# A change to a kernel

A Trainium2 kernel in Tile. Each change is traced through the code before it is run; then its result is given, and at the end why.

## The inputs

From the reference program:

~~~python
D_MODEL = 2048
BATCH = 1
SEQ = 512
DEPTH = 1
ATTN_WIDTH = D_MODEL // 2
HEAD_DIM_ATTN = 128
N_HEADS_ATTN = ATTN_WIDTH // HEAD_DIM_ATTN
DILATION_PATTERNS = ((128, 1), (512, 4), (2048, 16))
RET_WIDTH = D_MODEL // 2
N_HEADS_RET = 4
RET_V_DIM = RET_WIDTH // N_HEADS_RET
RET_QK_DIM = RET_V_DIM // 2
RET_CHUNK = 128
MIX_WIDTH = ATTN_WIDTH + RET_WIDTH
IN_SPLIT_SIZES = (ATTN_WIDTH, ATTN_WIDTH, ATTN_WIDTH, ATTN_WIDTH,
                  N_HEADS_RET * RET_QK_DIM, N_HEADS_RET * RET_QK_DIM, RET_WIDTH, RET_WIDTH)
IN_PROJ_WIDTH = sum(IN_SPLIT_SIZES)
IN_SPLIT_IDX = tuple(int(i) for i in np.cumsum(IN_SPLIT_SIZES)[:-1])
NORM_EPS = 1e-6
MASK_VALUE = -1e30
kernel_name = "hybrid_dilated_attn_retention_encoder"
_drawn_inputs = setup_inputs
def setup_inputs(seed: int = 0) -> dict:
    key = jax.random.key(seed)
    ks = jax.random.split(key, 10)
    f32 = jnp.float32
    x = jax.random.normal(ks[0], (BATCH, SEQ, D_MODEL), f32)
    c = jax.random.normal(ks[1], (BATCH, D_MODEL), f32)
    norm_gain = 1.0 + 0.02 * jax.random.normal(ks[2], (DEPTH, D_MODEL), f32)
    w_ada = 0.5 * D_MODEL ** -0.5 * jax.random.normal(ks[3], (DEPTH, D_MODEL, 3 * D_MODEL), f32)
    b_ada = 0.02 * jax.random.normal(ks[4], (DEPTH, 3 * D_MODEL), f32)
    w_in = D_MODEL ** -0.5 * jax.random.normal(ks[5], (DEPTH, D_MODEL, IN_PROJ_WIDTH), f32)
    w_out = MIX_WIDTH ** -0.5 * jax.random.normal(ks[6], (DEPTH, MIX_WIDTH, D_MODEL), f32)
    gamma = 1.0 - jnp.exp2(-5.0 - jnp.arange(N_HEADS_RET, dtype=f32))
    base_logit = jnp.log(gamma) - jnp.log1p(-gamma)
    ret_decay_logit_f = base_logit[None] + 0.1 * jax.random.normal(ks[7], (DEPTH, N_HEADS_RET), f32)
    ret_decay_logit_b = base_logit[None] + 0.1 * jax.random.normal(ks[8], (DEPTH, N_HEADS_RET), f32)
    final_gain = 1.0 + 0.02 * jax.random.normal(ks[9], (D_MODEL,), f32)
    return {"x": x, "c": c, "norm_gain": norm_gain, "w_ada": w_ada, "b_ada": b_ada,
            "w_in": w_in, "w_out": w_out, "ret_decay_logit_f": ret_decay_logit_f,
            "ret_decay_logit_b": ret_decay_logit_b, "final_gain": final_gain}
def setup_inputs(seed=0):
    import zlib
    import numpy as np
    out = dict(_drawn_inputs(seed))
    spreads = {}
    factors = {'norm_gain': 8.0, 'b_ada': 3.662, 'final_gain': 2.789}
    for name, (base, spread) in spreads.items():
        noise = np.random.default_rng([zlib.crc32(name.encode()), seed]).standard_normal(out[name].shape)
        drawn = base * np.exp(spread * noise) if base else spread * noise
        out[name] = __import__('jax').numpy.asarray(drawn.astype(out[name].dtype))
    for name, factor in factors.items():
        out[name] = (out[name] * factor).astype(out[name].dtype)
    return out
~~~

## The kernel

This version passes the check below. Parts that the changes do not touch are left out, as marked.

~~~python
import math
from contextlib import ExitStack
import concourse.bass as bass
import concourse.tile as tile
from concourse import mybir
from concourse.masks import make_identity
from concourse._compat import with_exitstack
F32 = mybir.dt.float32
F32R = mybir.dt.float32r
I32 = mybir.dt.int32
AF = mybir.ActivationFunctionType
ALU = mybir.AluOpType
AX = mybir.AxisListType
PSUM = bass.MemoryType.PSUM
P = 128
D = 2048
S = 512
NT = S // P
NK = D // P
HD = 128
N_HEADS_A = 8
RET_V = 256
EPS = 1e-6
SLOPES = [2.0 ** (-8.0 * (h + 1.0) / N_HEADS_A) for h in range(N_HEADS_A)]
SCALE = HD ** -0.5
MASK = -1e30
TW = 2 * S - P
OFF = S - P
OFF_QA, OFF_KA, OFF_VA, OFF_ZA = 0, 1024, 2048, 3072
OFF_QR, OFF_KR, OFF_VR, OFF_ZR = 4096, 4608, 5120, 6144
UC = 256
CHUNKS = [1, 2, 2, 3, 4, 4]
N_PERSIST = 2
ADA_SPAN = 0.65
TAB_SPAN = 16
WARM = 9
WARM2 = 1
LATE_AT = 7, 8
LAG = 3
RAW, WB, LOOK, LEAD, EB, YB = 3, 3, 2, 4, 1, 22
GR = 2
GATE_RATE = 0.9
N_FIRST = 13
AR = 3
@with_exitstack
def trunk_kernel(ctx, tc, x, c, norm_gain, w_ada, b_ada, w_in, w_out, dec_f, dec_b, final_gain, out):
    nc = tc.nc
    x2, o2 = x[0], out[0]
    wi, wo, wa = w_in[0], w_out[0], w_ada[0]
    const = ctx.enter_context(tc.tile_pool(name="const", bufs=1))
    wp = ctx.enter_context(tc.tile_pool(name="wp", bufs=2))
    psP = ctx.enter_context(tc.tile_pool(name="psP", bufs=4, space=PSUM))
    psA = ctx.enter_context(tc.tile_pool(name="psA", bufs=3, space=PSUM))
    psM = ctx.enter_context(tc.tile_pool(name="psM", bufs=1, space=PSUM))
    small = ctx.enter_context(tc.tile_pool(name="small", bufs=8))
    def bank(pool, nm):
        return pool.tile([P, 512], F32, tag="b", name=nm)
    turn = [0]
    def bank4(nm):
        turn[0] += 1
        return bank(psA if turn[0] % 4 else psM, nm)
    def f32(ap):
        return ap.bitcast(F32)
    def raw_tile():
        return wp.tile([P, 1024], F32, tag="raw", name="raw", bufs=RAW)
    def rsqrt_mean(dst, ss, inv_n, n):
        ms = small.tile([P, 4], F32, tag="ms", name="ms")
        nc.vector.tensor_scalar(ms[:, :n], ss, inv_n, EPS, op0=ALU.mult, op1=ALU.add)
        nc.gpsimd.tensor_tensor(dst, ms[:, :n], mhalf[:, :n], op=ALU.pow)
    def mm3(o, lh, ll, rh, rl, start, stop, swap=False):
        nc.tensor.matmul(o, lh, rh, start=start, stop=False, skip_group_check=True)
        for a, b in ((ll, rh), (lh, rl)) if swap else ((lh, rl), (ll, rh)):
            nc.tensor.matmul(o, a, b, start=False, stop=stop and b is (rl if swap else rh), skip_group_check=True)
    c_row = const.tile([NK, P], F32, name="c_row")
    hp_scope = ExitStack()
    hp = hp_scope.enter_context(tc.tile_pool(name="hp", bufs=1, side="right"))
    hh = [hp.tile([P, S], F32R, name=f"hh{k}") for k in range(NK)]
    groups = [range(sum(CHUNKS[:i]), sum(CHUNKS[: i + 1])) for i in range(len(CHUNKS))]
    xt_tiles = {i: hp.tile([P, len(g), S], F32, tag=f"g{i}", name=f"xT{i}") for i, g in enumerate(groups) if i}
    xT = {k: xt_tiles[i][:, k - groups[i][0], :] for i in xt_tiles for k in groups[i]}
    hl = [None] * NK
    xn_scope = ExitStack()
    aap = xn_scope.enter_context(tc.tile_pool(name="aap", bufs=2, side="right"))
    x_scope = ExitStack()
    xp = x_scope.enter_context(tc.tile_pool(name="xp", bufs=1, side="right"))
    raw0 = []
    bg_row = const.tile([48, P], F32, name="bg_row")
    for n in range(4):
        raw = aap.tile([P, 1024], F32, tag="araw" if n < AR else "aacc", name="araw", bufs=AR if n < AR else None)
        rv = raw.rearrange("p (a b f) -> p a b f", a=4, b=2)
        for b in range(2):
            nc.sync.dma_start(
                rv[:, :, b],
                wa[n * 4 * P : (n + 1) * 4 * P, b * D : b * D + P].rearrange("(a p) f -> p a f", p=P),
            )
            if n + b == 0:
                nc.sync.dma_start(c_row, c.rearrange("b (k p) -> (b k) p", p=P))
        raw0.append(rv)
        if n == 1:
            nc.sync.dma_start(bg_row[0:32, :], b_ada[:, 0 : 2 * D].rearrange("b (k p) -> (b k) p", p=P))
            nc.sync.dma_start(bg_row[32:48, :], norm_gain.rearrange("b (k p) -> (b k) p", p=P))
    ssx = const.tile([P, NT, 2], F32, name="ssx")
    rsx = const.tile([P, NT], F32, name="rsx")
    xn = []
    for t in range(NT):
        xt = xp.tile([P, D], F32, name=f"xt{t}")
        for h in range(2):
            hs = slice(h * 1024, (h + 1) * 1024)
            nc.sync.dma_start(xt[:, hs], x2[t * P : (t + 1) * P, hs])
        xn.append(xt)
    ident = const.tile([P, P], F32, name="ident")
    make_identity(nc, ident)
    ones = const.tile([P, P], F32, name="ones")
    nc.gpsimd.memset(ones, 1.0)
    mhalf = const.tile([P, 4], F32, name="mhalf")
    nc.gpsimd.memset(mhalf, -0.5)
    mln2 = const.tile([P, 1], F32, name="mln2")
    nc.gpsimd.memset(mln2, -math.log(2.0))
    ps0 = bank(psM, "ps0")
    nc.tensor.transpose(ps0[:, 0:NK], c_row, ident[0:NK, 0:NK])
    ct = const.tile([P, NK], F32, name="ct")
    ce = const.tile([P, NK], F32, name="ce")
# ... lines 123 to 126 left out
    av = const.tile([P, NK], F32, name="av")
    sv = const.tile([P, NK], F32, name="sv")
    md = const.tile([P, 2 * NK], F32, name="md")
    pin = tc.keep_in_program_order
    marks = {}
    def after(ins, ref):
        tc.add_manual_dep(
            ins.ins,
            ref.ins.name,
            mybir.DependencyInfo(mybir.DependencyClass.NoSync, mybir.DependencyReason.DATA),
            reason="after",
        )
    def make_h(k, nk, k_first):
        tmp = aap.tile([P, S], F32, tag="ht", name="ht", bufs=4)
        a, b = av[:, k : k + 1], sv[:, k : k + 1]
        nc.scalar.activation(hh[k], xT[k], AF.Identity, scale=a, bias=b)
        if k_first == 1:
            nc.vector.tensor_scalar(tmp, xT[k], a, b, op0=ALU.mult, op1=ALU.add)
        else:
            nc.scalar.activation(tmp, xT[k], AF.Identity, scale=a, bias=b)
        tmps[k] = tmp
    def make_hl(k, nk, k_first):
        if k == k_first:
            i = [g[0] for g in groups].index(k)
            new = hp.tile([P, nk, S], F32R, tag=f"g{i}", name=f"hl{k}")
            for j in range(nk):
                hl[k + j] = new[:, j, :]
        nc.vector.tensor_tensor(hl[k], tmps[k], f32(hh[k]), op=ALU.subtract)
    tmps = {}
    def h_pieces(k0, nk):
        return [(lambda f=f, k=k: f(k, nk, k0)) for f in (make_h, make_hl) for k in range(k0, k0 + nk)]
    def ada_pieces(k0, nk):
        n = nk * P
        acc = aap.tile([P, 2, 4 * P], F32, tag="aacc", name="aacc")
        npc = max(1, 1024 // (2 * n))
        raws = {}
        def load(kr):
            raw = aap.tile([P, 1024], F32, tag="araw", name="araw", bufs=AR)
            rv = raw[:, : npc * 2 * n].rearrange("p (a b f) -> p a b f", a=npc, b=2)
            src = wa[kr * P : (kr + npc) * P, 0 : 2 * D].rearrange(
                "(a p) (b f) -> p a b f", p=P, b=2
            )[:, :, :, k0 * P : k0 * P + n]
            if npc == 1:
                nc.sync.dma_start(rv[:, 0], src[:, 0])
            else:
                for b in range(2):
                    nc.sync.dma_start(rv[:, :, b], src[:, :, b])
            raws[kr] = rv
# ... lines 175 to 188 left out
        def sums():
# ... lines 190 to 203 left out
            for b in range(2):
# ... lines 205 to 210 left out
                for j in range(nk):
                    junk = aap.tile([P, P], F32, tag="junk", name="junk")
# ... lines 213 to 220 left out
        def step(i):
            if i >= AR:
                add(krs[i - AR])
            if i < len(krs):
                load(krs[i])
        return (
            [(lambda i=i: step(i)) for i in range(len(krs) + AR)]
            + [sums]
            + h_pieces(k0, nk)
        )
    nc.tensor.transpose(ps0[:, 64:112], bg_row, ident[0:48, 0:48])
    bg = const.tile([P, 48], F32, name="bg")
    nc.vector.tensor_copy(bg, ps0[:, 64:112])
    nc.vector.tensor_scalar_add(bg[:, 16:32], bg[:, 16:32], 1.0)
    acc0 = [aap.tile([P, 2 * P], F32, tag="acc0", name="acc0") for _ in range(2)]
    for k in range(NK):
        rv, c1 = raw0[k // 4][:, k % 4], ct[:, k : k + 1]
        if k < 2:
            nc.vector.tensor_scalar_mul(acc0[k], rv, c1)
        else:
            nc.vector.scalar_tensor_tensor(acc0[k % 2], rv, c1, acc0[k % 2], op0=ALU.mult, op1=ALU.add)
    rsb = aap.tile([P, S], F32, name="rsb", bufs=1)
    def sums0():
        psa = bank(psA, "psa")
        for i in range(2):
            for b in range(2):
                nc.tensor.matmul(
                    psa[:, b : b + 1], acc0[i][:, b * P : (b + 1) * P], ones[:, 0:1],
                    start=i + b == 0, stop=i == 1, skip_group_check=True,
                )
        return psa
    def shift_scale0(psa):
        nc.vector.tensor_tensor(sv[:, 0:1], psa[:, 0:1], bg[:, 0:1], op=ALU.add)
        nc.vector.tensor_tensor(av[:, 0:1], psa[:, 1:2], bg[:, NK : NK + 1], op=ALU.add)
        nc.vector.tensor_tensor(av[:, 0:1], av[:, 0:1], bg[:, 32:33], op=ALU.mult)
    def squares(t, h):
        sq = xp.tile([P, 1024], F32, tag="sq", name="sq")
        v = xn[t][:, h * 1024 : (h + 1) * 1024]
        marks["sq"] = pin(nc.scalar.activation(sq, v, AF.Square, accum_out=ssx[:, t, h : h + 1]))
    mss = {}
    def half_root(t):
        ms = mss[t] = small.tile([P, 2], F32, tag="ms2", name="ms2", bufs=2)
        pin(nc.vector.tensor_scalar(ms[:, 0:1], ssx[:, t, 0:1], 1.0 / D, EPS, op0=ALU.mult, op1=ALU.add))
    def roots(t):
        if t not in mss:
            half_root(t)
        ms = mss[t]
        pin(
            nc.vector.scalar_tensor_tensor(
                ms[:, 1:2], ssx[:, t, 1:2], 1.0 / D, ms[:, 0:1], op0=ALU.mult, op1=ALU.add
            )
        )
        nc.gpsimd.tensor_tensor(rsx[:, t : t + 1], ms[:, 1:2], mhalf[:, 0:1], op=ALU.pow)
    dgs = {}
    psbs = {}
    def diagonal(t):
        dg = dgs[t] = xp.tile([P, P], F32, tag="dg", name="dg", bufs=2)
        marks["dg"] = pin(nc.vector.tensor_scalar_mul(dg, ident, rsx[:, t : t + 1]))
    def spread(t):
        psb = bank(psA, "psb")[:, 0:P]
        pin(nc.tensor.matmul(psb, ones, dgs[t], start=True, stop=True))
        psbs[t] = psb
    def spread_out(t):
        pin(nc.vector.tensor_copy(rsb[:, t * P : (t + 1) * P], psbs[t]))
    psx = {}
    def turned(t, b):
        ps = psx[t, b] = bank(psP, "psx")
        for j in range(b == 0, 4):
            k = 4 * b + j
            pin(nc.tensor.transpose(ps[:, j * P : (j + 1) * P], xn[t][:, k * P : (k + 1) * P], ident))
    def turned_scaled(t, b):
        ps = psx[t, b] = bank(psP, "psx")
        for j in range(4):
            k = 4 * b + j
            pin(
                nc.tensor.matmul(
                    ps[:, j * P : (j + 1) * P], xn[t][:, k * P : (k + 1) * P], dgs[t], start=True, stop=True
                )
            )
    def pieces(b):
        for i, g in enumerate(groups):
            lo, hi = max(g[0], 4 * b), min(g[-1] + 1, 4 * b + 4)
            if i and lo < hi:
                yield i, g, lo, hi
    def evacuated(t, b):
        for i, g, lo, hi in pieces(b):
            dst = xt_tiles[i][:, lo - g[0] : hi - g[0], t * P : (t + 1) * P]
            src = psx[t, b][:, (lo - 4 * b) * P : (hi - 4 * b) * P].rearrange("p (k f) -> p k f", k=hi - lo)
            pin(nc.scalar.copy(dst, src))
    def scaled(t, b):
        rt = rsb[:, t * P : (t + 1) * P].rearrange("p (a f) -> p a f", a=1)
        for i, g, lo, hi in pieces(b):
            dst = xt_tiles[i][:, lo - g[0] : hi - g[0], t * P : (t + 1) * P]
            src = psx[t, b][:, (lo - 4 * b) * P : (hi - 4 * b) * P].rearrange("p (k f) -> p k f", k=hi - lo)
            pin(nc.vector.tensor_tensor(dst, src, rt.to_broadcast([P, hi - lo, P]), op=ALU.mult))
    def k0_part(t):
        o = psk3[:, 0:P] if t == 3 else psk[:, t * P : (t + 1) * P]
        pin(nc.tensor.matmul(o, xn[t][:, 0:P], dgs[t], start=True, stop=True))
    hl[0] = hp.tile([P, 1, S], F32R, tag="g0", name="hl0")[:, 0, :]
    tmp0 = aap.tile([P, S], F32, tag="ht", name="ht", bufs=4)
    def h0_sum(cols, src):
        a, b = av[:, 0:1], sv[:, 0:1]
        marks["hh"] = pin(nc.scalar.activation(hh[0][:, cols], src, AF.Identity, scale=a, bias=b))
        pin(nc.vector.tensor_scalar(tmp0[:, cols], src, a, b, op0=ALU.mult, op1=ALU.add))
    def h0_low(cols):
        marks["hl"] = pin(nc.vector.tensor_tensor(hl[0][:, cols], tmp0[:, cols], f32(hh[0][:, cols]), op=ALU.subtract))
    for _ in range(WARM):
        pin(nc.tensor.matmul(ps0[:, 128:256], ones, ident, start=True, stop=True))
    turned(0, 0)
    turned(0, 1)
    for _ in range(WARM2):
        pin(nc.tensor.matmul(ps0[:, 128:256], ones, ident, start=True, stop=True))
    turned(0, 3)
    for t in range(2):
        squares(t, 0)
        squares(t, 1)
    roots(0)
    psa = sums0()
    psk = bank(psA, "psk")
    diagonal(0)
    shift_scale0(psa)
    spread(0)
    k0_part(0)
    spread_out(0)
    for t in range(2):
        turned_scaled(t, 2)
        evacuated(t, 2)
        squares(t + 2, 0)
        squares(t + 2, 1)
        scaled(t, 0)
        turned(t + 1, 0)
        half_root(t + 1)
        scaled(t, 1)
        turned(t + 1, 1)
        roots(t + 1)
        scaled(t, 3)
        if t == 0:
            turned(1, 3)
        diagonal(t + 1)
        if t == 1:
            half_root(3)
        spread(t + 1)
        k0_part(t + 1)
        spread_out(t + 1)
    marks["conv1"] = [marks["sq"]]
    psk3 = bank(psM, "psk3")
    turned_scaled(2, 2)
    turned_scaled(2, 3)
    roots(3)
    scaled(2, 0)
    turned(3, 0)
    diagonal(3)
    marks["conv1"].append(marks["dg"])
    k0_part(3)
    A, B = slice(0, 3 * P), slice(3 * P, S)
    evacuated(2, 2)
    h0_sum(A, psk[:, A])
    scaled(2, 1)
    turned(3, 1)
    h0_sum(B, psk3[:, 0:P])
    h0_low(A)
    h0_low(B)
    spread(3)
    turned(3, 2)
    evacuated(2, 3)
    turned(3, 3)
    spread_out(3)
    scaled(3, 0)
    scaled(3, 1)
    late = [lambda b=b: scaled(3, b) for b in (2, 3)]
    x_scope.close()
    dlt = const.tile([P, TW], F32, name="dlt")
    lcn = const.tile([P, TW], F32, name="lcn")
    lg = const.tile([P, 8], F32, name="lg")
    nlg = const.tile([P, 8], F32, name="nlg")
    def table_pieces(scratch):
        V = nc.vector
# ... lines 398 to 400 left out
        def p0():
            nc.gpsimd.iota(ti, pattern=[[1, TW]], base=-OFF, channel_multiplier=-1)
            V.tensor_copy(dlt, ti)
            nc.scalar.activation(lcn, dlt, AF.Abs)
        def p1():
            V.tensor_single_scalar(t2, lcn, 256.0, op=ALU.is_le)
            V.tensor_single_scalar(lcn, lcn, 64.0, op=ALU.is_le)
        def p2():
            V.tensor_single_scalar(ti, ti, 15, op=ALU.bitwise_and)
            V.scalar_tensor_tensor(lcn, ti, 0.0, lcn, op0=ALU.is_equal, op1=ALU.add)
        def p3():
            V.tensor_single_scalar(ti, ti, 3, op=ALU.bitwise_and)
            V.scalar_tensor_tensor(t2, ti, 0.0, t2, op0=ALU.is_equal, op1=ALU.mult)
        def p4():
            V.tensor_tensor(lcn, lcn, t2, op=ALU.add)
            V.tensor_scalar(t2, lcn, 2.0, math.log(2.0), op0=ALU.is_equal, op1=ALU.mult)
        def p5():
            V.tensor_scalar(tf, lcn, 3.0, math.log(3.0), op0=ALU.is_equal, op1=ALU.mult)
            V.tensor_tensor(t2, t2, tf, op=ALU.add)
        def p6():
            V.tensor_scalar(tf, lcn, 0.0, MASK, op0=ALU.is_equal, op1=ALU.mult)
            V.tensor_tensor(lcn, t2, tf, op=ALU.add)
        def p7():
            dec = pools["w"].tile([P, 8], F32, name="dec")
            nc.sync.dma_start(dec[:, 0:4], dec_f[0:1, :].to_broadcast([P, 4]))
            nc.sync.dma_start(dec[:, 4:8], dec_b[0:1, :].to_broadcast([P, 4]))
            e8 = small.tile([P, 8], F32, tag="e8", name="e8", bufs=1)
            z8 = small.tile([P, 8], F32, tag="z8", name="z8", bufs=1)
            q8 = small.tile([P, 8], F32, tag="q8", name="q8", bufs=1)
# ... lines 430 to 444 left out
    yp = ctx.enter_context(tc.tile_pool(name="yp", bufs=YB))
    ytiles = [None] * NK
    def y_new(k):
        ytiles[k] = yp.tile([P, S], F32, tag="y", name=f"y{k}")
        return ytiles[k]
    queue = []
    pending = []
    hold_queue = False
    def conv(src, n):
        hi = wp.tile([P, 512], F32R, tag="whi", name="whi", bufs=WB)
        lo = wp.tile([P, 512], F32R, tag="wlo", name="wlo", bufs=WB)
# ... lines 456 to 459 left out
        c1 = nc.scalar.copy(dh, src)
# ... lines 461 to 473 left out
        def ld():
            if "raw" not in st:
                raw = raw_tile()
                rv = raw[:, : nk * m * UC].rearrange("p (k f) -> p k f", k=nk)
                nc.sync.dma_start(
                    rv,
                    wi[k0 * P : (k0 + nk) * P, lo_c : lo_c + m * UC].rearrange("(k p) f -> p k f", p=P),
                )
                st["raw"] = rv
        def cv(j):
            off = (c0s[j] - lo_c) // UC
            if nk == 1:
                if off // 2 not in st:
                    a, b = off // 2 * 512, min(off // 2 * 512 + 512, m * UC)
                    st[off // 2] = conv(st["raw"][:, 0, a:b], b - a)
                w = st[off // 2]
                o = off % 2 * UC
                return w[0][:, o : o + UC], w[1][:, o : o + UC]
            return conv(st["raw"][:, :, off * UC : (off + 1) * UC], nk * UC)
        return [(ld, lambda j=j: cv(j)) for j in range(m)]
    def run_queue():
        while queue:
            f = queue.pop(0)
            if f is None:
                return
            f()
    loaded = []
    def feed(item):
        if item is not None:
            if item["load"]:
                item["load"]()
            loaded.append(item)
        if len(loaded) > (LEAD if item is not None else 0):
            it = loaded.pop(0)
            pending.append((it, it["conv"]()))
        if len(pending) > (LOOK if item is not None else 0):
            flush_one()
    def flush_one():
        item, wt = pending.pop(0)
        item["mm"](wt)
        if not hold_queue:
            run_queue()
    def flush():
        while loaded or pending:
            feed(None)
    def unit_items(mode, c0, k0, nk, pss, start, stop, post, cvf=None):
        items = []
        hold = {}
# ... lines 522 to 524 left out
            def ld(a=a):
                m = min(4, nk - a)
                raw = raw_tile()
                nc.sync.dma_start(
                    raw[:, : m * UC].rearrange("p (k f) -> p k f", k=m),
                    wi[(k0 + a) * P : (k0 + a + m) * P, c0 : c0 + UC].rearrange(
                        "(k p) f -> p k f", p=P
                    ),
                )
                hold["raw", a] = raw
            def cv(a=a, kk=kk):
                return conv(hold["raw", a // 4 * 4][:, (a % 4) * UC : (a % 4 + len(kk)) * UC], len(kk) * UC)
# ... lines 537 to 564 left out
    cur = {}
    def split(hi, lo, src, scale=1.0):
        nc.scalar.activation(hi, src, AF.Copy, scale=scale)
        if scale == 1.0:
            nc.vector.tensor_tensor(lo, src, f32(hi), op=ALU.subtract)
        else:
            nc.vector.scalar_tensor_tensor(lo, src, scale, f32(hi), op0=ALU.mult, op1=ALU.subtract)
    def ev_split(key, scale, g):
        def ev(srcs):
            for i in range(2):
                h = pools["w"].tile([P, 512], F32R, tag=f"{key}h{i}", name=f"{key}h{i}", bufs=1)
                l = pools["w"].tile([P, 512], F32R, tag=f"{key}l{i}", name=f"{key}l{i}", bufs=1)
                split(h, l, srcs[i], scale)
                cur[f"{key}h{i}", g], cur[f"{key}l{i}", g] = h, l
        return ev
    spare = {}
    def ev_v(g, alt=False):
        def ev(srcs):
            if alt:
                if "v" not in spare:
                    spare["v"] = [yp.tile([P, 512], F32R, tag="y", name=f"vx{i}") for i in range(4)]
                h, l = spare["v"][:2], spare["v"][2:]
            else:
                h = [pools["w"].tile([P, 512], F32R, tag=f"vh{i}", name=f"vh{i}", bufs=1) for i in range(2)]
                l = [pools["w"].tile([P, 512], F32R, tag=f"vl{i}", name=f"vl{i}", bufs=1) for i in range(2)]
            for i in range(2):
                split(h[i], l[i], srcs[i])
            cur["vh", g], cur["vl", g] = h, l
        return ev
    def vpart(v, j, es=slice(0, UC)):
        return v[j // 2][:, j % 2 * UC : (j % 2 + 1) * UC][:, es]
    def ev_z(g, alt=False):
        def ev(srcs):
            if alt and "g" not in spare:
                spare["g"] = [yp.tile([P, 512], F32, tag="y", name=f"gx{i}") for i in range(2)]
            for i in range(2):
                if alt:
                    s = spare["g"][i]
                else:
                    s = pools["w"].tile([P, 512], F32, tag=f"g{i}", name=f"g{i}", bufs=1)
                e = pools["w"].tile([P, 512], F32, tag="e", name="e", bufs=EB)
# ... lines 606 to 612 left out
    def pair_units(g):
        return {
            "q": ("T", OFF_QA + g * UC, ev_split("q", SCALE, g)),
            "k": ("T", OFF_KA + g * UC, ev_split("k", 1.0, g)),
            "v": ("N", OFF_VA + g * UC, ev_v(g)),
            "z": ("T", OFF_ZA + g * UC, ev_z(g)),
        }
    def attention(hd, i2):
        st = {}
        def begin():
            for n in ("qh", "ql", "kh", "kl", "g"):
                st[n] = cur[f"{n}{i2}", hd // 2]
            st["vh"], st["vl"] = cur["vh", hd // 2], cur["vl", hd // 2]
            wk = pools["w"]
            ad = wk.tile([P, TW], F32, tag="tab", name="ad", bufs=1)
            nc.scalar.activation(ad, dlt, AF.Abs, scale=SLOPES[hd])
            nc.vector.tensor_tensor(ad, lcn, ad, op=ALU.subtract)
            st["ad"] = ad
            st["pth"] = wk.tile([P, NT, S], F32R, tag="pth", name="pth", bufs=1)
            st["ptl"] = wk.tile([P, NT, S], F32R, tag="ptl", name="ptl", bufs=1)
        def scores(tiles):
            wk = pools["w"]
            pts = []
            for i in tiles:
# ... lines 637 to 639 left out
                pt = wk.tile([P, S], F32, tag="p", name="pt", bufs=2)
                nm = small.tile([P, 1], F32, tag="nm", name="nm")
                den = small.tile([P, 1], F32, tag="den", name="den")
# ... lines 643 to 651 left out
        def trans():
            for i, (pt, den) in st["p"]:
                qs = slice(i * P, (i + 1) * P)
                tp_ = bank4("tp")
                for j in range(NT):
                    nc.tensor.transpose(tp_[:, j * P : (j + 1) * P], pt[:, j * P : (j + 1) * P], ident)
                tv = tp_.rearrange("p (j t) -> p j t", j=NT)
                nc.scalar.copy(st["pth"][:, :, qs], tv)
                nc.vector.tensor_tensor(
                    st["ptl"][:, :, qs], tv, f32(st["pth"][:, :, qs]), op=ALU.subtract
                )
        def pv():
            op = bank4("op")
            es = slice(i2 * P, (i2 + 1) * P)
            for j in range(NT):
                mm3(
                    op, vpart(st["vh"], j, es), vpart(st["vl"], j, es),
                    st["pth"][:, j, :], st["ptl"][:, j, :], j == 0, j == NT - 1,
                )
            nc.vector.tensor_tensor(y_new(hd), op, st["g"], op=ALU.mult)
# ... lines 672 to 675 left out
    def retention(r, i2):
        st = {}
        def begin():
# ... lines 679 to 682 left out
            dt = wk.tile([P, TW], F32, tag="tab", name="dt", bufs=1)
# ... lines 684 to 690 left out
            st["pth"] = wk.tile([P, NT, S], F32R, tag="pth", name="pth", bufs=1)
            st["ptl"] = wk.tile([P, NT, S], F32R, tag="ptl", name="ptl", bufs=1)
            st["ss"] = small.tile([P, 4], F32, tag="ss", name="ss")
            st["ops"] = []
        def scores(tiles):
            wk = pools["w"]
            for j in tiles:
                js = slice(j * P, (j + 1) * P)
                sp = bank4("sp")
                mm3(sp, st["kh"][:, js], st["kl"][:, js], st["qh"], st["ql"], True, True)
                pt = wk.tile([P, S], F32, tag="p", name="pt", bufs=2)
                nc.vector.tensor_tensor(pt, sp, st["dt"][:, OFF - P * j : OFF - P * j + S], op=ALU.mult)
                nc.scalar.copy(st["pth"][:, j, :], pt)
                nc.vector.tensor_tensor(st["ptl"][:, j, :], pt, f32(st["pth"][:, j, :]), op=ALU.subtract)
        def pv(b):
# ... lines 706 to 715 left out
            for i in (2 * b, 2 * b + 1):
                o = op[:, (i % 2) * RET_V : (i % 2 + 1) * RET_V]
                sc = pools["w"].tile([P, RET_V], F32, tag="yn", name="sc", bufs=2)
                nc.scalar.activation(sc, o, AF.Square, accum_out=st["ss"][:, i : i + 1])
            if b == 1:
                st["rs"] = small.tile([P, 4], F32, tag="rs", name="rs")
                rsqrt_mean(st["rs"], st["ss"], 1.0 / RET_V, 4)
        def fin():
            tps = [bank4("tp") for _ in range(2)]
            for i in range(NT):
                o = st["ops"][i // 2][:, (i % 2) * RET_V : (i % 2 + 1) * RET_V]
                gsrc = cur[f"g{i // 2}", 20 + r][:, (i % 2) * RET_V : (i % 2 + 1) * RET_V]
                yn = pools["w"].tile([P, RET_V], F32, tag="yn", name="yn", bufs=2)
# ... lines 729 to 746 left out
    def heads(g):
        return attention(2 * g, 0) + attention(2 * g + 1, 1)
    pu = [pair_units(g) for g in range(4)]
    ph1 = [pu[g][n] for g in range(4) for n in "qkvz"][:N_FIRST]
    NU = len(ph1)
# ... lines 752 to 755 left out
    GROUPS = [[0], [1]] + [list(range(i, NU, 4)) for i in (2, 3, 4, 5)]
    ORDER = [u for g in GROUPS for u in g]
    for u in range(N_PERSIST, NU):
        accs[u] = [yp.tile([P, 512], F32, tag="y", name=f"acc{u}_{i}") for i in range(2)]
    wk_scope = ExitStack()
    k0 = 0
    agenda = {}
    fed = 0
    for i, f in zip(LATE_AT, late):
        agenda.setdefault(i, []).append(f)
    def plan(fs, start, span):
        for i, f in enumerate(fs):
            agenda.setdefault(start + (i * span) // len(fs), []).append(f)
    def open_wk():
        xn_scope.close()
        pools["w"] = wk_scope.enter_context(tc.tile_pool(name="wk", bufs=1))
        tabs = pools["w"].tile([P, NT * S], F32, tag="pth", name="tabs", bufs=1)
        plan(table_pieces(tabs), fed + 1, TAB_SPAN)
    def feed_next(item):
        nonlocal fed
        feed(item)
        fed += 1
        for f in agenda.pop(fed - 1, ()):
            f()
    for ci, nk in enumerate(CHUNKS):
        lastc = ci == len(CHUNKS) - 1
        items = []
        order = ORDER
        if (len(CHUNKS) - 1 - ci) % 2:
            order = order[::-1]
        if lastc:
# ... lines 787 to 841 left out
    def gate_pieces(h):
        st = {}
        gs = slice(2 * D + h * 512, 2 * D + (h + 1) * 512)
        def load(kr):
            raws[h * NK + kr] = pools["w"].tile([P, 512], F32, tag="graw", name="graw", bufs=GR)
            nc.sync.dma_start(raws[h * NK + kr], wa[kr * P : (kr + 1) * P, gs])
        def add(kr):
            raw = raws[h * NK + kr]
            if kr == 0:
                st["acc"] = pools["w"].tile([P, 512], F32, tag="gacc", name="gacc", bufs=1)
                nc.vector.tensor_scalar_mul(st["acc"], raw, ct[:, 0:1])
            else:
                nc.vector.scalar_tensor_tensor(
                    st["acc"], raw, ct[:, kr : kr + 1], st["acc"], op0=ALU.mult, op1=ALU.add
                )
        def total():
            row = pools["w"].tile([1, 512], F32, tag="grow", name="grow", bufs=1)
            nc.sync.dma_start(row, b_ada[0:1, gs])
            ps = bank4("psg")[0:1, :]
            nc.tensor.matmul(ps, ones[:, 0:1], st["acc"], start=True, stop=True)
            nc.vector.tensor_tensor(row, row, ps, op=ALU.add)
            nc.sync.dma_start(grow_d[0:1, h * 512 : (h + 1) * 512], row)
        return load, add, total
    dramp = ctx.enter_context(tc.tile_pool(name="dramp", bufs=1, space=bass.MemoryType.DRAM))
    grow_d = dramp.tile([1, D], F32, name="grow_d")
# ... lines 867 to 870 left out
        def step(n=n):
            if n >= GR:
                gp[(n - GR) // NK][1]((n - GR) % NK)
            if n < 4 * NK:
                gp[n // NK][0](n % NK)
# ... lines 876 to 880 left out
    def some_gate(due):
        gcount[0] += 1
        while gate and (due is None or gcount[0] * GATE_RATE >= n_gate - len(gate)):
            f = gate.pop(0)
            if f is not None:
                f()
            if due is not None:
                break
    held = []
    def whole(mode, c0, post):
        def pss():
            while len(held) > 1:
                f = queue.pop(0)
                if f is not None:
                    f()
            held.append(c0)
            return [bank(psP, "pp") for _ in range(2)]
        for it in unit_items(mode, c0, 0, NK, pss, True, True, post):
            feed_next(it)
            if c0 >= OFF_QR:
                some_gate(True)
    def run_unit(unit, after=()):
        mode, c0, ev = unit
        def post(ps):
            def evac():
                ev(ps)
                held.pop(0)
            queue.append(evac)
            queue.extend(after)
        whole(mode, c0, post)
# ... lines 911 to 915 left out
    rv = [("N", OFF_VR + i * UC, ev_v(20 + i, i % 2 == 1)) for i in range(4)]
# ... lines 917 to 930 left out
    def out_items(c0, n, pss, post):
# ... lines 932 to 936 left out
            def ld(kk=kk):
                raw = raw_tile()
                nc.sync.dma_start(
                    raw.rearrange("p (k f) -> p k f", k=per),
                    wo[kk[0] * P : (kk[0] + per) * P, c0 : c0 + n].rearrange("(k p) f -> p k f", p=P),
                )
                hold["raw", kk[0]] = raw
            def cv(kk=kk):
                return conv(hold["raw", kk[0] // per * per][:, (kk[0] % per) * n : (kk[0] % per) * n + 512], 512)
# ... lines 946 to 961 left out
        return items
    def post_g(dg, outs):
        for t in range(NT):
            queue.extend([lambda t=t: finish(t, dg * 512, 512, outs[t], dg), None])
    def ysplit(k):
        nc.scalar.copy(yh[k], ytiles[k])
        nc.vector.tensor_tensor(yl[k], ytiles[k], f32(yh[k]), op=ALU.subtract)
# ... lines 969 to 978 left out
    opA = ctx.enter_context(tc.tile_pool(name="opA", bufs=1, side="right"))
    for k in range(NK):
        hi = opA.tile([P, S], F32R, name=f"yh{k}")
        lo = opA.tile([P, S], F32R, name=f"yl{k}")
# ... lines 983 to 988 left out
    def first(wt):
        mm_first(wt)
        yh[0], yl[0] = y0
# ... lines 992 to 1005 left out
    opB = ctx.enter_context(tc.tile_pool(name="opB", bufs=1))
    res = []
    for t in range(NT):
        res.append(opB.tile([P, D], F32, name=f"res{t}"))
    fbc = opB.tile([P, D], F32, name="fbc")
    gbc = opB.tile([P, D], F32, name="gbc")
    ssf = opB.tile([P, NT, 5], F32, name="ssf")
    sst = opB.tile([P, NT], F32, name="sst")
    rsf = opB.tile([P, NT], F32, name="rsf")
    def columns(g):
        cs = slice(g * 512, (g + 1) * 512)
        fg = final_gain.rearrange("(a d) -> a d", a=1)
        return (
            [lambda: nc.sync.dma_start(gbc[:, cs], grow_d[0:1, cs].to_broadcast([P, 512]))]
            + [lambda t=t: nc.sync.dma_start(res[t][:, cs], x2[t * P : (t + 1) * P, cs]) for t in range(NT)]
            + [lambda: nc.sync.dma_start(fbc[:, cs], fg[0:1, cs].to_broadcast([P, 512]))]
        )
    def finish(t, c0, n, ps, slot):
        cs = slice(c0, c0 + n)
        tmp = opB.tile([P, 512], F32, tag="otmp", name="otmp", bufs=2)
# ... lines 1026 to 1037 left out
        if slot == 4:
            ms = small.tile([P, 4], F32, tag="ms", name="ms")
# ... lines 1040 to 1044 left out
    def store(t):
        for j in range(4):
            v = res[t][:, j * 512 : (j + 1) * 512]
            if j == 1:
                nc.scalar.activation(v, v, AF.Copy, scale=rsf[:, t : t + 1])
            else:
                nc.vector.tensor_scalar_mul(v, v, rsf[:, t : t + 1])
            (nc.scalar if j % 2 else nc.sync).dma_start(o2[t * P : (t + 1) * P, j * 512 : (j + 1) * 512], v)
    def run_items(items, side):
        done = 0
        for n, it in enumerate(items):
            feed(it)
            upto = min(len(side), (len(side) * (n + 1) + len(items) - 1) // len(items))
            for f in side[done:upto]:
                f()
            done = upto
    side = [lambda k=k: ysplit(k) for k in [*range(ny, NK), 0]] + columns(0)
    def last_load(k, i):
# ... lines 1063 to 1069 left out
        raw = hold_ll["raw"]
        hi = yp.tile([P, 512], F32R, tag="y", name="lhi")
        lo = yp.tile([P, 512], F32R, tag="y", name="llo")
# ... lines 1073 to 1080 left out
    for dg in (1, 2):
# ... lines 1082 to 1089 left out
    def halves():
        b = [bank4("po") for _ in range(2)]
        return [(b[t // 2][:, (t % 2) * 256 : (t % 2 + 1) * 256], t % 2 == 0) for t in range(NT)]
    def post3(outs):
        for t in range(NT):
            queue.extend([lambda t=t: finish(t, 1536, 256, outs[t], 3), None])
# ... lines 1096 to 1101 left out
        ps = bank(psP, "po")[:, :256]
# ... lines 1103 to 1107 left out
_INS = ["x", "c", "norm_gain", "w_ada", "b_ada", "w_in", "w_out",
        "ret_decay_logit_f", "ret_decay_logit_b", "final_gain"]
def kernel(**inputs):
# ... lines 1111 to 1117 left out
    for name in _INS:
        a = _np.ascontiguousarray(inputs[name])
        arrays[f"in_{name}_dram"] = a
        args.append(nc.dram_tensor(f"in_{name}_dram", a.shape, _mybir.dt.from_np(a.dtype), kind="ExternalInput").ap())
    args.append(nc.dram_tensor("out_0_dram", (1, S, D), F32, kind="ExternalOutput").ap())
# ... lines 1123 to 1127 left out
~~~

## The check

Each version is built for the chip and then run in the instruction-level simulator with its race detector on. The run must end, and the outputs must be finite and agree with the reference within bounds. A version can fail by a data race, a semaphore race, a deadlock, NaN or inf, wrong values, a read of memory that it has not written, or a refusal by the build. The simulator fills memory that was never written with NaN and refuses most reads of bytes that still belong to an earlier tile. Tile gives a tile its slot at its first write; tiles of one tag take their slots in the order in which the code first writes them, while other ready work may be reordered; a deadlock over slots is found when the kernel is built.

## Change 1, to the kernel above

~~~diff
--- before.py
+++ after.py
@@ -33,15 +33,13 @@
 N_PERSIST = 2
 ADA_SPAN = 0.65
 TAB_SPAN = 16
-WARM = 9
-WARM2 = 1
-LATE_AT = 7, 8
+WARM = 6
 LAG = 3
-RAW, WB, LOOK, LEAD, EB, YB = 3, 3, 2, 4, 1, 22
+RAW, RAW1, WB, LOOK, LEAD, LEAD1, EB, YB = 3, 3, 3, 2, 4, 8, 1, 22
 GR = 2
 GATE_RATE = 0.9
 N_FIRST = 13
-AR = 3
+AR = 6
 @with_exitstack
 def trunk_kernel(ctx, tc, x, c, norm_gain, w_ada, b_ada, w_in, w_out, dec_f, dec_b, final_gain, out):
     nc = tc.nc
@@ -61,7 +59,11 @@
         return bank(psA if turn[0] % 4 else psM, nm)
     def f32(ap):
         return ap.bitcast(F32)
+    early = {"on": True, "n": 0}
     def raw_tile():
+        early["n"] += 1
+        if early["on"] and early["n"] % 2 == 0:
+            return aap.tile([P, 1024], F32, tag="raw1", name="raw1", bufs=RAW1)
         return wp.tile([P, 1024], F32, tag="raw", name="raw", bufs=RAW)
     def rsqrt_mean(dst, ss, inv_n, n):
         ms = small.tile([P, 4], F32, tag="ms", name="ms")
@@ -83,31 +85,29 @@
     aap = xn_scope.enter_context(tc.tile_pool(name="aap", bufs=2, side="right"))
     x_scope = ExitStack()
     xp = x_scope.enter_context(tc.tile_pool(name="xp", bufs=1, side="right"))
-    raw0 = []
     bg_row = const.tile([48, P], F32, name="bg_row")
-    for n in range(4):
-        raw = aap.tile([P, 1024], F32, tag="araw" if n < AR else "aacc", name="araw", bufs=AR if n < AR else None)
-        rv = raw.rearrange("p (a b f) -> p a b f", a=4, b=2)
-        for b in range(2):
-            nc.sync.dma_start(
-                rv[:, :, b],
-                wa[n * 4 * P : (n + 1) * 4 * P, b * D : b * D + P].rearrange("(a p) f -> p a f", p=P),
-            )
-            if n + b == 0:
-                nc.sync.dma_start(c_row, c.rearrange("b (k p) -> (b k) p", p=P))
-        raw0.append(rv)
-        if n == 1:
-            nc.sync.dma_start(bg_row[0:32, :], b_ada[:, 0 : 2 * D].rearrange("b (k p) -> (b k) p", p=P))
-            nc.sync.dma_start(bg_row[32:48, :], norm_gain.rearrange("b (k p) -> (b k) p", p=P))
+    raw0 = [xp.tile([P, NK, P], F32, name=f"raw0{b}") for b in range(2)]
+    xn = [xp.tile([P, D], F32, name=f"xt{t}") for t in range(NT)]
+    def load0(q, b, i):
+        q.dma_start(
+            raw0[b][:, i * 8 : (i + 1) * 8],
+            wa[i * 8 * P : (i + 1) * 8 * P, b * D : b * D + P].rearrange("(a p) f -> p a f", p=P),
+        )
+    def load_x(q, t):
+        q.dma_start(xn[t], x2[t * P : (t + 1) * P, :])
+    nc.sync.dma_start(c_row, c.rearrange("b (k p) -> (b k) p", p=P))
+    load_x(nc.scalar, 0)
+    load0(nc.sync, 0, 0)
+    load_x(nc.scalar, 2)
+    load0(nc.sync, 1, 0)
+    load0(nc.scalar, 0, 1)
+    nc.gpsimd.dma_start(bg_row[0:32, :], b_ada[:, 0 : 2 * D].rearrange("b (k p) -> (b k) p", p=P))
+    nc.gpsimd.dma_start(bg_row[32:48, :], norm_gain.rearrange("b (k p) -> (b k) p", p=P))
+    load_x(nc.sync, 1)
+    load_x(nc.sync, 3)
+    load0(nc.sync, 1, 1)
     ssx = const.tile([P, NT, 2], F32, name="ssx")
     rsx = const.tile([P, NT], F32, name="rsx")
-    xn = []
-    for t in range(NT):
-        xt = xp.tile([P, D], F32, name=f"xt{t}")
-        for h in range(2):
-            hs = slice(h * 1024, (h + 1) * 1024)
-            nc.sync.dma_start(xt[:, hs], x2[t * P : (t + 1) * P, hs])
-        xn.append(xt)
     ident = const.tile([P, P], F32, name="ident")
     make_identity(nc, ident)
     ones = const.tile([P, P], F32, name="ones")
@@ -232,90 +232,53 @@
     bg = const.tile([P, 48], F32, name="bg")
     nc.vector.tensor_copy(bg, ps0[:, 64:112])
     nc.vector.tensor_scalar_add(bg[:, 16:32], bg[:, 16:32], 1.0)
-    acc0 = [aap.tile([P, 2 * P], F32, tag="acc0", name="acc0") for _ in range(2)]
-    for k in range(NK):
-        rv, c1 = raw0[k // 4][:, k % 4], ct[:, k : k + 1]
-        if k < 2:
-            nc.vector.tensor_scalar_mul(acc0[k], rv, c1)
-        else:
-            nc.vector.scalar_tensor_tensor(acc0[k % 2], rv, c1, acc0[k % 2], op0=ALU.mult, op1=ALU.add)
-    rsb = aap.tile([P, S], F32, name="rsb", bufs=1)
-    def sums0():
-        psa = bank(psA, "psa")
-        for i in range(2):
-            for b in range(2):
+    psa = bank(psA, "psa")
+    psk = bank(psA, "psk")
+    def sums0(b, i):
+        for a in range(8 * i, 8 * i + 8):
+            pin(
                 nc.tensor.matmul(
-                    psa[:, b : b + 1], acc0[i][:, b * P : (b + 1) * P], ones[:, 0:1],
-                    start=i + b == 0, stop=i == 1, skip_group_check=True,
+                    psa[:, b : b + 1], raw0[b][:, a, :], ct[:, a : a + 1],
+                    start=a + b == 0, stop=a == NK - 1, skip_group_check=True,
                 )
-        return psa
-    def shift_scale0(psa):
-        nc.vector.tensor_tensor(sv[:, 0:1], psa[:, 0:1], bg[:, 0:1], op=ALU.add)
-        nc.vector.tensor_tensor(av[:, 0:1], psa[:, 1:2], bg[:, NK : NK + 1], op=ALU.add)
-        nc.vector.tensor_tensor(av[:, 0:1], av[:, 0:1], bg[:, 32:33], op=ALU.mult)
-    def squares(t, h):
-        sq = xp.tile([P, 1024], F32, tag="sq", name="sq")
-        v = xn[t][:, h * 1024 : (h + 1) * 1024]
-        marks["sq"] = pin(nc.scalar.activation(sq, v, AF.Square, accum_out=ssx[:, t, h : h + 1]))
-    mss = {}
-    def half_root(t):
-        ms = mss[t] = small.tile([P, 2], F32, tag="ms2", name="ms2", bufs=2)
-        pin(nc.vector.tensor_scalar(ms[:, 0:1], ssx[:, t, 0:1], 1.0 / D, EPS, op0=ALU.mult, op1=ALU.add))
-    def roots(t):
-        if t not in mss:
-            half_root(t)
-        ms = mss[t]
+            )
+    def shift_scale0():
+        pin(nc.vector.tensor_tensor(sv[:, 0:1], psa[:, 0:1], bg[:, 0:1], op=ALU.add))
+        pin(nc.vector.tensor_tensor(av[:, 0:1], psa[:, 1:2], bg[:, NK : NK + 1], op=ALU.add))
+        pin(nc.vector.tensor_tensor(av[:, 0:1], av[:, 0:1], bg[:, 32:33], op=ALU.mult))
+    def squares(t):
+        sa = aap.tile([P, 1024], F32, tag="raw1", name="sqa", bufs=RAW1)
+        sd = aap.tile([P, 1024], F32, tag="aacc", name="sqd")
+        marks["sq"] = pin(nc.scalar.activation(sa, xn[t][:, 0:1024], AF.Square, accum_out=ssx[:, t, 0:1]))
+        v = xn[t][:, 1024:2048]
+        pin(nc.vector.tensor_tensor_reduce(sd, v, v, 1.0 / D, EPS, ALU.mult, ALU.add, ssx[:, t, 1:2]))
+        ms = small.tile([P, 1], F32, tag="ms1", name="ms1", bufs=2)
         pin(
             nc.vector.scalar_tensor_tensor(
-                ms[:, 1:2], ssx[:, t, 1:2], 1.0 / D, ms[:, 0:1], op0=ALU.mult, op1=ALU.add
+                ms, ssx[:, t, 0:1], 1.0 / D, ssx[:, t, 1:2], op0=ALU.mult, op1=ALU.add
             )
         )
-        nc.gpsimd.tensor_tensor(rsx[:, t : t + 1], ms[:, 1:2], mhalf[:, 0:1], op=ALU.pow)
-    dgs = {}
-    psbs = {}
-    def diagonal(t):
-        dg = dgs[t] = xp.tile([P, P], F32, tag="dg", name="dg", bufs=2)
-        marks["dg"] = pin(nc.vector.tensor_scalar_mul(dg, ident, rsx[:, t : t + 1]))
-    def spread(t):
-        psb = bank(psA, "psb")[:, 0:P]
-        pin(nc.tensor.matmul(psb, ones, dgs[t], start=True, stop=True))
-        psbs[t] = psb
-    def spread_out(t):
-        pin(nc.vector.tensor_copy(rsb[:, t * P : (t + 1) * P], psbs[t]))
+        nc.gpsimd.tensor_tensor(rsx[:, t : t + 1], ms, mhalf[:, 0:1], op=ALU.pow)
+    def scaled(t, a, b):
+        v = xn[t][:, a:b]
+        marks["sc"] = pin(nc.vector.tensor_scalar_mul(v, v, rsx[:, t : t + 1]))
     psx = {}
-    def turned(t, b):
+    def k0_part(t):
+        o = psk3[:, 0:P] if t == 3 else psk[:, t * P : (t + 1) * P]
+        pin(nc.tensor.transpose(o, xn[t][:, 0:P], ident))
+    def turned(t, b, pin=pin):
         ps = psx[t, b] = bank(psP, "psx")
         for j in range(b == 0, 4):
             k = 4 * b + j
             pin(nc.tensor.transpose(ps[:, j * P : (j + 1) * P], xn[t][:, k * P : (k + 1) * P], ident))
-    def turned_scaled(t, b):
-        ps = psx[t, b] = bank(psP, "psx")
-        for j in range(4):
-            k = 4 * b + j
-            pin(
-                nc.tensor.matmul(
-                    ps[:, j * P : (j + 1) * P], xn[t][:, k * P : (k + 1) * P], dgs[t], start=True, stop=True
-                )
-            )
-    def pieces(b):
+    def evacuated(t, b, eng):
         for i, g in enumerate(groups):
             lo, hi = max(g[0], 4 * b), min(g[-1] + 1, 4 * b + 4)
             if i and lo < hi:
-                yield i, g, lo, hi
-    def evacuated(t, b):
-        for i, g, lo, hi in pieces(b):
-            dst = xt_tiles[i][:, lo - g[0] : hi - g[0], t * P : (t + 1) * P]
-            src = psx[t, b][:, (lo - 4 * b) * P : (hi - 4 * b) * P].rearrange("p (k f) -> p k f", k=hi - lo)
-            pin(nc.scalar.copy(dst, src))
-    def scaled(t, b):
-        rt = rsb[:, t * P : (t + 1) * P].rearrange("p (a f) -> p a f", a=1)
-        for i, g, lo, hi in pieces(b):
-            dst = xt_tiles[i][:, lo - g[0] : hi - g[0], t * P : (t + 1) * P]
-            src = psx[t, b][:, (lo - 4 * b) * P : (hi - 4 * b) * P].rearrange("p (k f) -> p k f", k=hi - lo)
-            pin(nc.vector.tensor_tensor(dst, src, rt.to_broadcast([P, hi - lo, P]), op=ALU.mult))
-    def k0_part(t):
-        o = psk3[:, 0:P] if t == 3 else psk[:, t * P : (t + 1) * P]
-        pin(nc.tensor.matmul(o, xn[t][:, 0:P], dgs[t], start=True, stop=True))
+                dst = xt_tiles[i][:, lo - g[0] : hi - g[0], t * P : (t + 1) * P]
+                src = psx[t, b][:, (lo - 4 * b) * P : (hi - 4 * b) * P].rearrange("p (k f) -> p k f", k=hi - lo)
+                pin(eng(dst, src))
+    act, dve = nc.scalar.copy, nc.vector.tensor_copy
     hl[0] = hp.tile([P, 1, S], F32R, tag="g0", name="hl0")[:, 0, :]
     tmp0 = aap.tile([P, S], F32, tag="ht", name="ht", bufs=4)
     def h0_sum(cols, src):
@@ -324,70 +287,42 @@
         pin(nc.vector.tensor_scalar(tmp0[:, cols], src, a, b, op0=ALU.mult, op1=ALU.add))
     def h0_low(cols):
         marks["hl"] = pin(nc.vector.tensor_tensor(hl[0][:, cols], tmp0[:, cols], f32(hh[0][:, cols]), op=ALU.subtract))
+    sums0(0, 0)
+    sums0(1, 0)
+    for t in range(NT):
+        squares(t)
+        if t == 3:
+            psk3 = bank(psM, "psk3")
+            sums0(0, 1)
+        scaled(t, 0, P)
+        k0_part(t)
+        if t == 3:
+            break
+        scaled(t, P, 1024)
+        turned(t, 0)
+        turned(t, 1)
+        evacuated(t, 0, dve)
+        scaled(t, 1024, D)
+        evacuated(t, 1, act)
+        turned(t, 2)
+        turned(t, 3)
+        evacuated(t, 2, act)
+        evacuated(t, 3, act)
+    marks["conv1"] = [marks["sq"], marks["sc"]]
+    sums0(1, 1)
     for _ in range(WARM):
         pin(nc.tensor.matmul(ps0[:, 128:256], ones, ident, start=True, stop=True))
-    turned(0, 0)
-    turned(0, 1)
-    for _ in range(WARM2):
-        pin(nc.tensor.matmul(ps0[:, 128:256], ones, ident, start=True, stop=True))
-    turned(0, 3)
-    for t in range(2):
-        squares(t, 0)
-        squares(t, 1)
-    roots(0)
-    psa = sums0()
-    psk = bank(psA, "psk")
-    diagonal(0)
-    shift_scale0(psa)
-    spread(0)
-    k0_part(0)
-    spread_out(0)
-    for t in range(2):
-        turned_scaled(t, 2)
-        evacuated(t, 2)
-        squares(t + 2, 0)
-        squares(t + 2, 1)
-        scaled(t, 0)
-        turned(t + 1, 0)
-        half_root(t + 1)
-        scaled(t, 1)
-        turned(t + 1, 1)
-        roots(t + 1)
-        scaled(t, 3)
-        if t == 0:
-            turned(1, 3)
-        diagonal(t + 1)
-        if t == 1:
-            half_root(3)
-        spread(t + 1)
-        k0_part(t + 1)
-        spread_out(t + 1)
-    marks["conv1"] = [marks["sq"]]
-    psk3 = bank(psM, "psk3")
-    turned_scaled(2, 2)
-    turned_scaled(2, 3)
-    roots(3)
-    scaled(2, 0)
-    turned(3, 0)
-    diagonal(3)
-    marks["conv1"].append(marks["dg"])
-    k0_part(3)
+    shift_scale0()
     A, B = slice(0, 3 * P), slice(3 * P, S)
-    evacuated(2, 2)
     h0_sum(A, psk[:, A])
-    scaled(2, 1)
-    turned(3, 1)
     h0_sum(B, psk3[:, 0:P])
     h0_low(A)
     h0_low(B)
-    spread(3)
-    turned(3, 2)
-    evacuated(2, 3)
-    turned(3, 3)
-    spread_out(3)
-    scaled(3, 0)
-    scaled(3, 1)
-    late = [lambda b=b: scaled(3, b) for b in (2, 3)]
+    scaled(3, P, 1024)
+    scaled(3, 1024, D)
+    for b in range(4):
+        turned(3, b, lambda ins: ins)
+    late = [lambda b=b: evacuated(3, b, act if b % 2 else dve) for b in range(4)]
     x_scope.close()
     dlt = const.tile([P, TW], F32, name="dlt")
     lcn = const.tile([P, TW], F32, name="lcn")
@@ -503,11 +438,16 @@
             if item["load"]:
                 item["load"]()
             loaded.append(item)
-        if len(loaded) > (LEAD if item is not None else 0):
+        lead = LEAD1 if early["on"] else LEAD
+        while len(loaded) > (lead if item is not None else 0):
             it = loaded.pop(0)
             pending.append((it, it["conv"]()))
-        if len(pending) > (LOOK if item is not None else 0):
+            if item is None:
+                break
+        while len(pending) > (LOOK if item is not None else 0):
             flush_one()
+            if item is None:
+                break
     def flush_one():
         item, wt = pending.pop(0)
         item["mm"](wt)
@@ -761,8 +701,8 @@
     k0 = 0
     agenda = {}
     fed = 0
-    for i, f in zip(LATE_AT, late):
-        agenda.setdefault(i, []).append(f)
+    for i, f in enumerate(late):
+        agenda.setdefault(LEAD1 + LOOK + i, []).append(f)
     def plan(fs, start, span):
         for i, f in enumerate(fs):
             agenda.setdefault(start + (i * span) // len(fs), []).append(f)
@@ -779,6 +719,7 @@
             f()
     for ci, nk in enumerate(CHUNKS):
         lastc = ci == len(CHUNKS) - 1
+        early["on"] = ci < len(CHUNKS) - 2
         items = []
         order = ORDER
         if (len(CHUNKS) - 1 - ci) % 2:
~~~

### Trace

**Step 1. Hunks in order.**
- Constants: `WARM` 9 to 6, `WARM2` and `LATE_AT` gone, new `RAW1 = 3` and `LEAD1 = 8`, `AR` 3 to 6 (tag `araw` gets 6 slots of 4 KiB).
- `raw_tile`: every second tile comes from `aap` tag `raw1` while `early["on"]`.
- Loads: `raw0` becomes two `[P, 16, P]` tiles in `xp`; `xn` tiles are loaded whole over the sync and scalar queues; `bg_row` is loaded on gpsimd.
- Opening sums: `sums0(b, i)` becomes matmuls of `raw0` against `ct` into `psa`; `psa` and `psk` (pool `psA`) are created at once; `acc0`, `rsb`, `dg`, `psb` go.
- `squares` uses tags `raw1` and `aacc`, and half of it runs on Vector; `scaled` scales `xn` in place; `k0_part` becomes a transpose; `evacuated` takes an engine.
- Driver: a new loop over t. `psk3` (pool `psM`) is created in trip 3, and the `WARM` matmuls into `ps0` now come after the loop.
- `feed`: lead 8 while early, with while loops. The agenda for `late` starts at `LEAD1 + LOOK`. `early["on"]` is set per chunk.

**Step 2. Loads.** Four `load0` calls cover (b, i) = (0,0), (1,0), (0,1), (1,1), each filling `raw0[b][:, i*8:(i+1)*8]`. All 16 k of both b are written before a read of them is issued. `load_x` covers t = 0, 2, 1, 3. The queues differ, but each tile carries its own tracked dependency. `c_row` and both parts of `bg_row` (0:32, 32:48) are still written. Every reader has a writer.

**Step 3. Can the two sums in one bank clear each other?** `start=a + b == 0` is true only for a = 0, b = 0. That matmul clears the written-bits of the bank `psa` and overwrites column 0. Column 1 is first written by b = 1, a = 0 without start; its bit is clear, so it overwrites. Later a values add, up to a = 15. The order of first writes is pinned: `sums0(0, 0)`, then `sums0(1, 0)`. The halves i = 1 follow with start false, and transposes in between go to other banks. The arithmetic is sum over k and p of w·c with `raw0[b][:, a, :]` as stationary operand, giving 128 rows by one column. That is the same quantity as the old accumulate-then-ones form. No flag fault here.

**Step 4. Squares.** The Scalar half gives the sum over columns 0:1024. The Vector half, read as scale 1/D and seed EPS, gives sum/D + EPS. Then `ms` = ssx0/D + ssx1, which is the mean plus EPS, and the power −0.5 follows. GpSimd's operands are in SBUF. The printed text does not show the signature of `tensor_tensor_reduce`, so its argument order stays open. `v` is both inputs, so the quadrants agree.

**Step 5. In-place scaling against the transposes.** Trip 0: `scaled(0, 0, P)`, `k0_part(0)` reads 0:P; `scaled(0, P, 1024)`, `turned(0, 0)` for k = 1..3 and `turned(0, 1)` for k = 4..7; `scaled(0, 1024, D)`, then `turned(0, 2)` and `turned(0, 3)`. Each transpose follows its scale in program order and is tracked. Column 0 of `psx[t, 0]` is unwritten, but `evacuated` starts at `max(g[0], 0)` for groups with i ≥ 1, so lo = 1 and it is never read.

**Step 6. psP slots.** Four banks, four `turned` per trip, each evacuated in its trip for t = 0, 1, 2. In trip 3 four are written and held for `late`. With lead 8 and look 2 the first mm comes at feed index 10, and `late` runs at 10..13. If that mm needs a psP bank, its release waits on copies by Scalar and Vector, and those copies read only `psx`. They are pinned too, so each follows the instruction traced before it on its engine. How conv and the accumulators interleave is partly left out.

**Step 7. psM slots.** The pool is `psM = ... bufs=1`, one tag `b`. Its tiles here are `ps0 = bank(psM, "ps0")`, first written by the transpose of `c_row`, and `psk3 = bank(psM, "psk3")`. Question: is `ps0` finished before the first write of `psk3`?
Formerly all `WARM` and `WARM2` matmuls into `ps0[:, 128:256]` stood before `psk3`. Now, by hand:
- t = 0, 1, 2: `k0_part(t)` writes `psk[:, t*P:(t+1)*P]` in psA. `psM` is untouched.
- t = 3: `psk3 = bank(psM, "psk3")`; `sums0(0, 1)`; `scaled(3, 0, P)`; `k0_part(3)` has o = `psk3[:, 0:P]` and issues `pin(nc.tensor.transpose(o, ...))`. This is the first write of `psk3` and asks for the only slot. Then `break`.
- After the loop: `sums0(1, 1)`, pinned, then six times `pin(nc.tensor.matmul(ps0[:, 128:256], ones, ident, ...))`.

The slot of `ps0` is released only after all its accessors, and the six warm matmuls are accessors. So `k0_part(3)` waits for the release, and the release waits for the sixth warm matmul.

**Step 8. Could the scheduler move the warm matmuls ahead?** They read only `ones` and `ident` and otherwise follow the earlier accesses to `ps0`, so unpinned ones could go early. But `pin = tc.keep_in_program_order` wraps both the `k0_part(3)` transpose and the warm matmuls, and both are TensorE instructions. The warm matmuls therefore stay behind `k0_part(3)`. The cycle closes: `k0_part(3)` → slot of `ps0` → last warm matmul → program order after `k0_part(3)`. It does not depend on timing, and bank 2 of `psM` does not exist.

**Step 9. psA, for comparison.** `psa`, `psk` and one spare fill `bufs=3`. The last readers of the first two are `shift_scale0` and `h0_sum`, and nothing in the opening asks for a fourth bank. No second cycle.

**Step 10. SBUF space.** `xp` is now 16 + 32 = 48 KiB. `aap` is 24 (`araw`) + 8 (`aacc`) + 12 (`raw1`) + 8 (`ht`) + 1 (`junk`) = 53 KiB. `hp` holds 64, `wp` 12 + 6 + 6 = 24, and the printed `const` tiles about 10. That is about 199 KiB plus `small`, against about 208 usable. After `x_scope.close()` the 48 are replaced by `yp` at 44. The omitted lines keep the total from being exact, but it appears to fit.

**Step 11. Feed loops.** When `early["on"]` drops, lead goes 8 to 4 and the while loop drains the surplus in order. With `item is None` each loop breaks after one, as the former if did. `raw1` has 3 slots and `raw` 3, for lead 8. A load can wait for an older conv, but these loads are not pinned by a printed line and convs precede in list order per tile. Whether the `aap` slots outlive `open_wk` depends on omitted lines.

**Step 12. Weighing.** The cycle over the single `psM` bank is certain on every schedule and is met while the kernel is built, before any value exists. The open points (reduce signature, space, `raw1` lifetime) are only possible. The forecast is that the build reports a deadlock between the first write to `psk3` and the release of `ps0`.

Verdict before the run: it deadlocks (chance of passing: 4 in 100).

### Result

The version deadlocked.

~~~text
DeadlockException: Deadlock detected!
Tile araw_401 (needed by I-402, InstDMACopy from kernel.py::173) is waiting for a slot of tag 'araw' (without tag= or offset=, a tile's tag is its name) of pool 'aap' (bufs=6); all of that tag's slots are held by araw_379, araw_382, araw_385, araw_390, araw_393, araw_396.
Tile psk3_285 (needed by I-295, InstMatmult from kernel.py::268) is waiting for a slot of tag 'b' of pool 'psM' (bufs=1); all of that tag's slots are held by ps0_135.
Tile raw1_506 (needed by I-507, InstDMACopy from kernel.py::413) is waiting for a slot of tag 'raw1' (without tag= or offset=, a tile's tag is its name) of pool 'aap' (bufs=3); all of that tag's slots are held by raw1_377, raw1_409, raw1_461.
Tile raw_524 (needed by I-525, InstDMACopy from kernel.py::413) is waiting for a slot of tag 'raw' (without tag= or offset=, a tile's tag is its name) of pool 'wp' (bufs=3); all of that tag's slots are held by raw_388, raw_439, raw_483.
If the tiles on a line above must be live at the same time, raise bufs= for their tag or give some of them another tag.
  line 1064, in kernel: with _tile.TileContext(nc) as tc:
~~~

## Trying a fix

Steps 7 and 8 found this fault: psk3_285 (I-295) waits for ps0_135, whose warm matmuls are pinned behind it. Writing them to psk3's unused columns ends ps0 early and keeps their new place. The araw, raw1 and raw lines likely follow from the blocked opening.

~~~diff
--- before.py
+++ after.py
@@ -312,5 +312,5 @@
     sums0(1, 1)
     for _ in range(WARM):
-        pin(nc.tensor.matmul(ps0[:, 128:256], ones, ident, start=True, stop=True))
+        pin(nc.tensor.matmul(psk3[:, 128:256], ones, ident, start=True, stop=True))
     shift_scale0()
     A, B = slice(0, 3 * P), slice(3 * P, S)
~~~

The last printed use of ps0 is now the copy into bg, so psk3 can take the only psM bank. A start in columns 128:256 clears the bank's written-bits but leaves the data in 0:128, which only Scalar and Vector read. The main risks are a second cycle over araw, raw1 or psP behind the left-out add and conv lines, and the values of tensor_tensor_reduce. Those weigh less than the closed cycle. Chance of passing: 77 in 100.

The patched version passed the check.

The run confirms that ending `ps0` before the first write of `psk3` removes the deadlock, and that the feared second cycle and wrong values did not appear; the patched version was not run on a chip. The patch cures the fault for the check. It adds one order: `h0_sum(B, psk3[:, 0:P])` now reads the tile and bank that the warm matmuls write, so it waits for them. Issuing the warm matmuls before the first write of `psk3` would also end `ps0` in time. Calling the loads' lines consequences rested on left-out lines.

## Why change 1 failed

The rule that decides the case is the slot rule: Tile gives a tile its slot at its first write and frees a slot only after every access to the tile that holds it. The first half stands with the check. The order on TensorE comes from `pin` in the code. Before the change, every `WARM` and `WARM2` matmul stood ahead of `psk3 = bank(psM, "psk3")`, so the only bank was free in time.

On a chip. The build stops while the instructions are being ordered, so no program exists and nothing reaches a chip.

The trace in hindsight. Steps 7 and 8 decided it, naming the slot, its holder and the pin that closes the cycle.

Step 11 is false at "convs precede in list order per tile". `feed` runs `item["load"]()` first and, while `early["on"]`, converts an item only when more than `LEAD1 = 8` are loaded, so later loads stand ahead of older convs in the code. The patched version passes with the three-slot tags unchanged, so this is no second fault. Step 6 is also wrong that four `psP` banks are written in trip 3: that trip breaks after `k0_part(3)`, and the four `turned(3, b, ...)` calls stand after the loop. This does not touch the verdict.

The pass of the patched version settles, for the check, the doubts on the reduce signature, the space total and the `raw1` lifetime. Steps 6, 10 and 11 rested partly on left-out lines.

To carry over. When instructions that read or write an old tile are moved, check whether any of them must now follow, through a pin or a dependency, the first write of the tile that needs its slot. With `bufs=1` that is the next tile of the tag.
